# A change to a kernel

A Trainium2 kernel in Tile for eight cores. Each change is traced through the code before it is run; then its result is given, and at the end why.

## The inputs

From the reference program:

~~~python
D_MODEL = 1024
BATCH = 1
SEQ = 1024
DEPTH = 2
N_A_LAYERS = DEPTH // 2
N_B_LAYERS = DEPTH - N_A_LAYERS
GLA_HEADS = 4
GLA_DK = D_MODEL // 2
GLA_DV = D_MODEL
GLA_HK = GLA_DK // GLA_HEADS
GLA_HV = GLA_DV // GLA_HEADS
GLA_GATE_RANK = 16
GLA_GATE_NORM = 16.0
GLA_CHUNK = 64
DIFF_HEADS = 8
DIFF_HD = D_MODEL // (2 * DIFF_HEADS)
DIFF_VD = 2 * DIFF_HD
DIFF_QK = DIFF_HEADS * 2 * DIFF_HD
DIFF_V = DIFF_HEADS * DIFF_VD
Q_BLOCK = 128
ROPE_THETA = 10000.0
D_FF = 2816
CONV_WIDTH = 3
EPS = 1e-6
kernel_name = 'yoco_gla_diffattn_convffn'
_drawn_inputs = setup_float32
def setup_float32(seed: int = 0) -> dict:
    key = jax.random.key(0)
    ks = jax.random.split(key, 24)
    def nrm(k, shape, scale):
        return jax.random.normal(k, shape, jnp.float32) * scale
    def gain(k, shape):
        return 1.0 + 0.02 * jax.random.normal(k, shape, jnp.float32)
    D = D_MODEL
    return {
        'x': nrm(ks[0], (BATCH, SEQ, D), 1.0),
        'attn_norm_w': gain(ks[1], (DEPTH, D)),
        'ffn_norm_w': gain(ks[2], (DEPTH, D)),
        'gla_w_qkvg': nrm(ks[3], (N_A_LAYERS, D, 2 * GLA_DK + 2 * GLA_DV), D ** -0.5),
        'gla_w_gk1': nrm(ks[4], (N_A_LAYERS, D, GLA_GATE_RANK), D ** -0.5),
        'gla_w_gk2': nrm(ks[5], (N_A_LAYERS, GLA_GATE_RANK, GLA_DK), GLA_GATE_RANK ** -0.5),
        'gla_b_gk': nrm(ks[6], (N_A_LAYERS, GLA_DK), 0.1),
        'gla_onorm_w': gain(ks[7], (N_A_LAYERS, GLA_HV)),
        'gla_w_o': nrm(ks[8], (N_A_LAYERS, GLA_DV, D), GLA_DV ** -0.5),
        'kv_norm_w': gain(ks[9], (D,)),
        'w_kv': nrm(ks[10], (D, DIFF_QK + DIFF_V), D ** -0.5),
        'diff_w_q': nrm(ks[11], (N_B_LAYERS, D, DIFF_QK), D ** -0.5),
        'diff_lambda': nrm(ks[12], (N_B_LAYERS, 4, DIFF_HD), 0.1),
        'diff_subln_w': gain(ks[13], (N_B_LAYERS, DIFF_VD)),
        'diff_w_o': nrm(ks[14], (N_B_LAYERS, DIFF_V, D), DIFF_V ** -0.5),
        'ffn_w_in': nrm(ks[15], (DEPTH, D, 2 * D_FF), D ** -0.5),
        'ffn_conv_w': nrm(ks[16], (DEPTH, CONV_WIDTH, 2 * D_FF), CONV_WIDTH ** -0.5),
        'ffn_conv_b': nrm(ks[17], (DEPTH, 2 * D_FF), 0.02),
        'ffn_w_out': nrm(ks[18], (DEPTH, D_FF, D), D_FF ** -0.5),
        'final_norm_w': gain(ks[19], (D,)),
    }
def setup_float32(seed=0):
    import zlib
    import numpy as np
    out = dict(_drawn_inputs(seed))
    spreads = {}
    factors = {'ffn_norm_w': 2.716,
     'gla_onorm_w': 3.798,
     'kv_norm_w': 3.954,
     'diff_subln_w': 5.78,
     'final_norm_w': 2.83}
    for name, (base, spread) in spreads.items():
        noise = np.random.default_rng([zlib.crc32(name.encode()), seed]).standard_normal(out[name].shape)
        drawn = base * np.exp(spread * noise) if base else spread * noise
        out[name] = __import__('jax').numpy.asarray(drawn.astype(out[name].dtype))
    for name, factor in factors.items():
        out[name] = (out[name] * factor).astype(out[name].dtype)
    return out
def setup_inputs():
    return {k: jnp.asarray(v).astype(jnp.bfloat16) for k, v in setup_float32(0).items()}
~~~

## The kernel

This version passes the check below.

~~~python
import math
from contextlib import ExitStack
import ml_dtypes
import numpy as np
import concourse.bass as bass
from concourse import mybir
BF = mybir.dt.bfloat16
F32 = mybir.dt.float32
FR = mybir.dt.float32r
HF = mybir.dt.float16
ACTF = mybir.ActivationFunctionType
ALU = mybir.AluOpType
AX = mybir.AxisListType
G8 = [list(range(8))]
S = 1024
FF = 2816
FC = 352
TM = (128, 128, 96)
EPS = 1e-6
LAM_INIT = 0.8 - 0.6 * math.exp(-0.3 * 1)
NEG = -1e30
PIECES = ((0, 1), (1, 2), (2, 4), (4, 8))
def input_shard_spec():
    return {
        "x": (None, ("core_a", "core_b", "hbm"), None),
        "gla_w_gk2": (None, None, ("core_a", "core_b")),
        "gla_b_gk": (None, ("core_a", "core_b")),
        "gla_onorm_w": (None, "hbm"),
        "diff_w_q": (None, None, ("core_a", "core_b", "hbm")),
    }
def _consts():
    bf = ml_dtypes.bfloat16
    ident = np.eye(128, dtype=np.float32)
    negones = -np.ones((128, 128), np.float32)
    q = np.arange(128)
    mask_qk = np.where(q[None, :] > q[:, None], NEG, 0.0)
    mask_kq = mask_qk.T.copy()
    perm = np.zeros((128, 128), np.float32)
    for m in range(128):
        if m % 64 < 32:
            perm[m + 32, m] = -1.0
        else:
            perm[m - 32, m] = 1.0
    gmask = (q[:, None] <= q[None, :]).astype(np.float32)
    cm = np.concatenate([ident, negones, mask_qk, mask_kq, perm, gmask], axis=1).astype(bf)
    pos = np.arange(S, dtype=np.float32)
    inv = (10000.0 ** (-np.arange(0, 64, 2, dtype=np.float32) / 64)).astype(np.float32)
    f = pos[:, None] * inv[None, :]
    emb = np.concatenate([f, f, f, f], axis=-1)
    rope = np.concatenate([np.cos(emb).T, np.sin(emb).T], axis=1).astype(np.float32)
    return np.ascontiguousarray(cm), np.ascontiguousarray(rope)
def kernel(tc, ins, outs):
    nc = tc.nc
    with nc.allow_low_precision(reason="bf16 activations"), ExitStack() as es:
        with tc.manual_schedule(engines={mybir.EngineType.PE}):
            _body(tc, nc, ins, outs[0], es)
def _body(tc, nc, ins, out, es):
    pid = nc.sync.partition_id()
    cm_np, rope_np = _consts()
    cm_d = nc.inline_tensor(cm_np, name="cm_const")
    rope_d = nc.inline_tensor(rope_np, name="rope_const")
    V, A, P, T = nc.vector, nc.scalar, nc.gpsimd, nc.tensor
    A.preload_act_table_set("softplus")
    wp = es.enter_context(tc.tile_pool(name="wp", bufs=1))
    act = es.enter_context(tc.tile_pool(name="act", bufs=1))
    def after(dma, ins_):
        tc.add_manual_dep(dma.ins, ins_.ins.name,
                          mybir.DependencyInfo(mybir.DependencyClass.Sync, mybir.DependencyReason.DATA),
                          reason="pace load")
    def kview(ap):
        return ap.rearrange("(k p) n -> p k n", p=128)
    x_own = wp.tile([128, 1024], BF, name="x_own")
    nc.sync.dma_start(out=x_own[:], in_=ins["x"][0])
    cm = wp.tile([128, cm_np.shape[1]], BF, name="cm")
    nattn = wp.tile([128, 1024], BF, name="nattn")
    A.dma_start(out=nattn[:], in_=ins["attn_norm_w"][0:1, :].to_broadcast([128, 1024]))
    A.dma_start(out=cm[:, 0:128], in_=cm_d[:, 0:128])
    ident = cm[:, 0:128]
    negones = cm[:, 128:256]
    mask_qk = cm[:, 256:384]
    mask_kq = cm[:, 384:512]
    perm = cm[:, 512:640]
    gmask = cm[:, 640:768]
    wq_d = kview(ins["gla_w_qkvg"][0])
    hoff = (pid >> 1) * 128
    wvg = wp.tile([128, 8, 144], BF, name="wvg")
    wraw = wp.tile([128, 3, 8, 128], BF, name="wraw", tag="wqkv")
    nc.sync.dma_start(out=wvg[:, :, 128:144], in_=kview(ins["gla_w_gk1"][0]))
    nc.sync.dma_start(out=wvg[:, :, 0:128], in_=wq_d[:, :, bass.ds(pid * 128 + 1024, 128)])
    rows = wp.tile([19, 128], BF, name="rows")
    wgk2 = wp.tile([16, 128], BF, name="wgk2")
    nc.sync.dma_start(out=rows[8:9, :], in_=ins["gla_b_gk"][:, :])
    nc.sync.dma_start(out=rows[9:10, :], in_=ins["gla_onorm_w"][:, :])
    nc.sync.dma_start(out=rows[10:11, :], in_=ins["diff_subln_w"][:, :])
    nc.sync.dma_start(out=rows[0:8, :], in_=ins["attn_norm_w"][1:2, :].rearrange("l (k p) -> (l k) p", p=128))
    nc.sync.dma_start(out=rows[11:19, :], in_=ins["kv_norm_w"][:].rearrange("(k p) -> k p", p=128))
    nc.sync.dma_start(out=wgk2[:], in_=ins["gla_w_gk2"][0])
    def load_wo(src, dep=None):
        t = wp.tile([128, 8, 1024], BF, name="wo", tag="wo", bufs=1)
        v = kview(src)
        for j in range(4):
            d = nc.sync.dma_start(out=t[:, 2 * j:2 * j + 2], in_=v[:, 2 * j:2 * j + 2])
            if dep is not None:
                after(d, dep)
        return t
    def load_win(l, dep=None):
        t = wp.tile([128, 8, 2 * FC], BF, name="win", tag="win", bufs=1)
        v = kview(ins["ffn_w_in"][l])
        for j in range(2):
            for half in (1, 0):
                d = nc.sync.dma_start(out=t[:, 4 * j:4 * j + 4, half * FC:(half + 1) * FC],
                                      in_=v[:, 4 * j:4 * j + 4, bass.ds(pid * FC + half * FF, FC)])
                if dep is not None:
                    after(d, dep)
        return t
    def load_wout(l, deps=(None, None, None)):
        t = wp.tile([128, 3, 8, 1024], BF, name="wout", tag="wout", bufs=1)
        v = ins["ffn_w_out"][l].rearrange("(r q) n -> q r n", q=FC)
        def piece(j, dep=None):
            m = TM[j]
            for r in range(4):
                d = nc.sync.dma_start(out=t[0:m, j, 2 * r:2 * r + 2], in_=v[j * 128:j * 128 + m, 2 * r:2 * r + 2])
                if dep is not None:
                    after(d, dep)
        return t, piece
    crow = wp.tile([8, 2, FC], BF, name="crow")
    nrows = wp.tile([128, 2, 1024], BF, name="nrows")
    def gla_loads(dep):
        after(nc.sync.dma_start(out=wraw[:, 1], in_=wq_d[:, :, bass.ds(hoff + 512, 128)]), dep)
        after(nc.sync.dma_start(out=wraw[:, 0], in_=wq_d[:, :, bass.ds(hoff, 128)]), dep)
        after(nc.sync.dma_start(out=wraw[:, 2], in_=wq_d[:, :, bass.ds(pid * 128 + 2048, 128)]), dep)
        after(nc.sync.dma_start(out=cm[:, 128:], in_=cm_d[:, 128:]), dep)
        wo = load_wo(ins["gla_w_o"][0], dep)
        for half in range(2):
            c0 = pid * FC + half * FF
            after(nc.sync.dma_start(out=crow[0:6, half, :],
                                    in_=ins["ffn_conv_w"][:, :, bass.ds(c0, FC)].rearrange("l j c -> (l j) c")), dep)
            after(nc.sync.dma_start(out=crow[6:8, half, :], in_=ins["ffn_conv_b"][:, bass.ds(c0, FC)]), dep)
        after(nc.sync.dma_start(out=nrows[:], in_=ins["ffn_norm_w"][:, :].unsqueeze(0).to_broadcast([128, 2, 1024])), dep)
        return wo, load_win(0, dep)
    wz = wp.tile([128, 512], BF, name="wz")
    V.memset(wz[:], 0.0)
    def warm(ps_ap, n, rhs=None):
        for _ in range(n):
            T.matmul(ps_ap, wz[:, 0:128], wz[:] if rhs is None else rhs, start=True, stop=True)
    def small(name, w=1, dt=F32):
        return act.tile([128, w], dt, name=name, tag="small%d" % w, bufs=8 if w < 16 else 1)
    def f4(name, shape=(128, 1024), dt=F32):
        return act.tile(list(shape), dt, name=name, tag="f4", bufs=7)
    def b2(name, shape=(128, 1024)):
        return act.tile(list(shape), BF, name=name, tag="b2", bufs=7)
    mhalf = wp.tile([128, 8], F32, name="mhalf")
    P.memset(mhalf[:], -0.5)
    epsc = wp.tile([128, 8], F32, name="epsc")
    P.memset(epsc[:], EPS)
    ones_col = wp.tile([128, 1], BF, name="ones_col")
    V.memset(ones_col[:], 1.0)
    mark = {}
    def halves(h):
        return [x[:] for x in h] if isinstance(h, list) else [h[:, 0:512], h[:, 512:1024]]
    def rstd_halves(h, dummy=None, mid=(2, 4), then=None):
        ss = small("ss", 2)
        for half in range(2):
            junk = b2("junk")
            A.activation(junk[:, 0:512], halves(h)[half], ACTF.Square, scale=1.0 / 32,
                         accum_out=ss[:, half:half + 1])
            if dummy is not None:
                warm(dummy, mid[half], junk[:, 0:512])
        if then is not None:
            then()
        r = small("r")
        V.tensor_scalar(r[:], ss[:, 0:1], EPS, ss[:, 1:2], ALU.add, ALU.add)
        P.tensor_tensor(r[:], r[:], mhalf[:, 0:1], ALU.pow)
        return r
    def norm_allgather(h, w, dummy, pX, tail=5, pre=3, mid=(2, 4), pieces=PIECES):
        hw = f4("hw", dt=FR)
        rd = act.tile([128, 128], FR, name="rd", bufs=1)
        mine = act.tile([128, 8, 128], HF, name="mine", tag="b2", bufs=7)
        every = act.tile([128, 8, 8, 128], HF, name="every", tag="big", bufs=2)
        def weighted(half):
            hs = slice(half * 512, half * 512 + 512)
            if w is None:
                V.tensor_copy(hw[:, hs], halves(h)[half])
            else:
                V.tensor_mul(hw[:, hs], halves(h)[half], w[:, hs])
        if pre:
            warm(dummy, pre)
        with tc.manual_schedule(engines={mybir.EngineType.DVE}):
            weighted(0)
            r = rstd_halves(h, dummy, mid, lambda: weighted(1))
            V.tensor_scalar(rd[:], ident, r[:], None, ALU.mult)
        with tc.collective(replica_groups=G8, shared_outs=[every[:]], sems=len(pieces)) as cc:
            tps = []
            for n, (a, b) in enumerate(pieces):
                again = n == 2 and pieces is PIECES
                tp = tps[0] if again else pX("tp", (128, 4, 128))
                tps.append(tp)
                o = 2 if again else 0
                for k in range(a, b):
                    T.matmul(tp[:, k - a + o, :], hw[:, k * 128:(k + 1) * 128], rd[:], start=True, stop=True)
                js = slice(a, b)
                mark["mine"] = (V.tensor_copy if n % 2 == 0 else A.copy)(mine[:, js], tp[:, o:o + b - a, :])
                inc = cc.remote_dma_broadcast_einops(every[:, :, js, :], mine[:, js, :], remote_sem=cc.sems[n],
                                                     repeat="R p k t -> S p R k t")
                cc.wait_inc(cc.sems[n], inc, acquire=[every[:, :, js, :]])
        if tail:
            warm(dummy, tail)
        return every
    def mm_group(tiles, every, halves_last=False):
        first = None
        for j, (a, b) in enumerate(PIECES):
            pairs = [(x, half) for x in tiles for half in range(2)]
            if j == len(PIECES) - 1 and halves_last:
                pairs = [(x, half) for half in range(2) for x in tiles]
            for (psum, w, m), half in pairs:
                for k in range(a, b):
                    i = T.matmul(psum[0:m, half * 512:(half + 1) * 512], w[:, k, :],
                                 every[:, half * 4:(half + 1) * 4, k, :], start=(k == 0), stop=(k == 7))
                    if j == len(PIECES) - 1 and first is None:
                        first = i
        return first
    ps_es = ExitStack()
    ps = ps_es.enter_context(tc.tile_pool(name="ps0", bufs=1, space=bass.MemoryType.PSUM))
    def pA(name, shape=(128, 512), dt=F32):
        return ps.tile(list(shape), dt, name=name, tag="A", bufs=8)
    pB = pA
    vec = wp.tile([128, 19], F32, name="vec")
    cvec = wp.tile([128, 2, 3, 8], F32, name="cvec")
    nbgk = wp.tile([128, 1], F32, name="nbgk")
    def hsl(half):
        return slice(half * 512, half * 512 + 512)
    vt = act.tile([128, 8, 144], BF, name="vt")
    rmask = f4("rmask")
    dec = act.tile([128, 16], F32, name="dec")
    dk = act.tile([128, 8, 2], F32, name="dk")
    stb = act.tile([128, 8, 128], BF, name="stb")
    pay = act.tile([128, 8, 65], F32, name="pay", tag="hT0", bufs=1)
    payb = pay[:].bitcast(BF)
    bd = b2("bd", (128, 8, 128))
    with tc.manual_schedule(engines={mybir.EngineType.DVE, mybir.EngineType.Activation, mybir.EngineType.Pool}):
        kp = [pA("kp") for _ in range(2)]
        qp = [pA("qp") for _ in range(2)]
        warm(kp[0][:], 8)
        P.memset(rmask[:], 1.0)
        P.memset(rmask[:].rearrange("p (n c) -> p n c", c=64)[:, :, 0:1], 0.0)
        pieces0 = ((0, 2), (2, 4), (4, 6), (6, 8))
        every = norm_allgather(x_own, nattn, kp[0][:], pA, tail=0, pre=0, mid=(2, 2), pieces=pieces0)
        wo0, win0 = gla_loads(mark["mine"])
        vpb = pA("vpb", (128, 19), BF)
        T.transpose(vpb[:], rows[:], ident[0:19, 0:19])
        V.tensor_copy(vec[:], vpb[:])
        V.tensor_scalar(nbgk[:], vec[:, 8:9], -1.0, None, ALU.mult)
        warm(kp[0][:], 6)
        t1 = b2("t1")
        k_in = b2("k_in")
        k_end = b2("k_end")
        q_in = b2("q_in")
        q_in2 = b2("q_in2")
        sp = f4("sp")
        bcum = f4("bcum")
        eb = f4("eb")
        enb = f4("enb")
        st = act.tile([128, 8, 128], F32, name="st", tag="big", bufs=2)
        vps = [pA("vps", (128, 3, 144)) for _ in range(3)]
        def v_mm(i, a, b):
            for k in range(a, b):
                m = T.matmul(vps[i // 3][:, i % 3, :], every[:, i, k, :], wvg[:, k, :],
                             start=(k == 0 and i % 3 == 0), stop=(k == 7 and (i % 3 == 2 or i == 7)),
                             skip_group_check=True)
            return m
        def proj(psum, c, half, a, b):
            for k in range(a, b):
                T.matmul(psum[half][:], wraw[:, c, k, :], every[:, half * 4:(half + 1) * 4, k, :],
                         start=(k == 0), stop=(k == 7))
        def vcopy(eng, g, lo, hi):
            n = 3 if g < 2 else 2
            (eng.copy if eng is A else eng.tensor_copy)(vt[:, 3 * g:3 * g + n, lo:hi], vps[g][:, 0:n, lo:hi])
        def gate_t1(g):
            t1p = pB("t1p", (128, 512), BF)
            for i in range(4):
                T.transpose(t1p[0:16, i * 128:(i + 1) * 128], vt[:, 4 * g + i, 128:144], ident)
            V.tensor_copy(t1[0:16, hsl(g)], t1p[0:16, :])
        def gate_z(g):
            z = pB("z", (128, 512))
            T.matmul(z[:], wgk2[:], t1[0:16, hsl(g)], start=True, stop=True)
            A.activation(sp[:, hsl(g)], z[:], ACTF.Softplus, scale=-1.0, bias=nbgk[:])
        def scan(g):
            V.tensor_tensor_scan(bcum[:, hsl(g)], rmask[:, hsl(g)], sp[:, hsl(g)], 0.0, ALU.mult, ALU.add)
        for a, b in pieces0[:-1]:
            for i in range(8):
                v_mm(i, a, b)
        a, b = pieces0[-1]
        for i in range(8):
            v_mm(i, a, b)
            if i in (2, 5, 7):
                vcopy(V, i // 3, 128, 144)
                vcopy(A, i // 3, 0, 128)
        proj(kp, 1, 0, 0, 2)
        gate_t1(0)
        gate_t1(1)
        proj(kp, 1, 0, 2, 5)
        gate_z(0)
        gate_z(1)
        scan(0)
        scan(1)
        proj(kp, 1, 0, 5, 8)
        proj(kp, 1, 1, 0, 8)
        proj(qp, 0, 0, 0, 8)
        proj(qp, 0, 1, 0, 8)
        bl = bcum[:].rearrange("p (n c) -> p n c", c=64)[:, :, 63]
        A.activation(dec[:], bl, ACTF.Exp, scale=-1.0 / 16)
        A.activation(dk[:, :, 1], dec[:].rearrange("p (i o) -> p i o", o=2)[:, :, 1], ACTF.Copy)
        d2 = dec[:].rearrange("p (i o) -> p i o", o=2)
        V.tensor_mul(dk[:, :, 0], d2[:, :, 0], d2[:, :, 1])
        for half in range(2):
            A.activation(enb[:, hsl(half)], bcum[:, hsl(half)], ACTF.Exp, scale=1.0 / 16)
            A.activation(eb[:, hsl(half)], bcum[:, hsl(half)], ACTF.Exp, scale=-1.0 / 16)
        def kend(half, eng):
            hs = hsl(half)
            eng.tensor_mul(k_end[:, hs].rearrange("p (n c) -> p n c", c=64),
                         k_in[:, hs].rearrange("p (n c) -> p n c", c=64),
                         dk[:, 4 * half:4 * half + 4, :].rearrange("p i o -> p (i o)").unsqueeze(2).to_broadcast([128, 8, 64]))
        def qpart(half, part=None):
            hs = hsl(half)
            def v4(ap):
                return ap[:, hs].rearrange("p (i o c) -> p i o c", o=2, c=64)
            for o in range(2):
                if part not in (None, o):
                    continue
                V.scalar_tensor_tensor(v4(q_in2 if o == 0 else q_in)[:, :, o, :],
                                       qp[half][:].rearrange("p (i o c) -> p i o c", o=2, c=64)[:, :, o, :], 128.0 ** -0.5,
                                       v4(eb)[:, :, o, :], ALU.mult, ALU.mult)
            if part in (None, 2):
                P.tensor_mul(v4(q_in2)[:, :, 1, :], v4(q_in)[:, :, 1, :],
                         dec[:, 8 * half:8 * half + 8].rearrange("p (i o) -> p i o", o=2)[:, :, 0:1]
                         .to_broadcast([128, 4, 64]))
        def ke_xpose(half):
            tp = pB("ketp", (128, 4, 128), BF)
            for j in range(4):
                i = 4 * half + j
                T.transpose(tp[:, j, :], k_end[:, i * 128:(i + 1) * 128], ident)
            A.copy(keT[:, 4 * half:4 * half + 4], tp[:])
        def scores(half):
            sps = pB("sps", (128, 4, 128))
            for j in range(4):
                t0 = (4 * half + j) * 128
                T.matmul(sps[0:64, j, :], k_in[:, t0:t0 + 64], q_in2[:, t0:t0 + 128], start=True, stop=True)
                T.matmul(sps[64:128, j, 0:64], k_in[:, t0 + 64:t0 + 128], q_in2[:, t0:t0 + 64], start=True, stop=True)
                T.matmul(sps[64:128, j, 64:128], k_in[:, t0 + 64:t0 + 128], q_in[:, t0 + 64:t0 + 128], start=True, stop=True)
            return sps
        def mask(half, sps):
            bs = slice(4 * half, 4 * half + 4)
            V.tensor_mul(bd[:, bs, :], sps[:], gmask.unsqueeze(1).to_broadcast([128, 4, 128]))
        def contrib(half):
            cps = pB("cps", (128, 4, 128))
            for j in range(4):
                i = 4 * half + j
                if i < 7:
                    T.matmul(cps[:, j, :], keT[:, i, :], vt[:, i, 0:128], start=True, stop=True)
            return cps
        def state(half, j, cps):
            i = 4 * half + j
            if i == 0:
                V.tensor_copy(st[:, 1, :], cps[:, 0, :])
            else:
                V.scalar_tensor_tensor(st[:, i + 1, :], st[:, i, :], dk[:, i, 0:1], cps[:, j, :], ALU.mult, ALU.add)
            A.copy(stb[:, i + 1, :], st[:, i + 1, :])
        def gates_out(half):
            A.activation(gr[:, hsl(half)], gp[half][:], ACTF.Silu)
        def out_half(half, dummy):
            op = pA("op")
            for j in range(4):
                i = 4 * half + j
                T.matmul(op[:, j * 128:(j + 1) * 128], vt[:, i, 0:128], bd[:, i, :], start=True, stop=(i == 0))
                if i > 0:
                    T.matmul(op[:, j * 128:(j + 1) * 128], stb[:, i, :], q_in2[:, i * 128:(i + 1) * 128],
                             start=False, stop=True)
            hs = hsl(half)
            A.activation(sq[:, hs], op[:], ACTF.Square)
            V.scalar_tensor_tensor(payb[:, 4 * half:4 * half + 4, 0:128], op[:].rearrange("p (s t) -> p s t", t=128),
                                   vec[:, 9:10], gr[:, hs].rearrange("p (s t) -> p s t", t=128), ALU.mult, ALU.mult)
            return dummy
        def out_ss(half, dummy):
            ssp = pB("ssp", (128, 4))
            warm(dummy[:], 2)
            for j in range(4):
                i = 4 * half + j
                T.matmul(ssp[:, j:j + 1], sq[:, i * 128:(i + 1) * 128], ones_col[:], start=True, stop=True)
            V.tensor_copy(pay[:, 4 * half:4 * half + 4, 64:65], ssp[:].unsqueeze(2))
        for half in range(2):
            V.tensor_mul(k_in[:, hsl(half)], kp[half][:], enb[:, hsl(half)])
            kend(half, V if half == 0 else P)
        gr = f4("gr")
        sq = b2("sq")
        keT = b2("keT", (128, 8, 128))
        gp = [pA("gp"), pA("gp")]
        def g_mm(half, ks):
            for k in ks:
                T.matmul(gp[half][:], wraw[:, 2, k, :], every[:, half * 4:(half + 1) * 4, k, :],
                         start=(k == 0), stop=(k == 7))
        g_mm(0, range(8))
        ke_xpose(0)
        g_mm(1, range(0, 4))
        c0 = contrib(0)
        qpart(0)
        ke_xpose(1)
        s0 = scores(0)
        g_mm(1, range(4, 8))
        gates_out(0)
        state(0, 0, c0)
        qpart(1, 0)
        state(0, 1, c0)
        qpart(1, 1)
        state(0, 2, c0)
        qpart(1, 2)
        state(0, 3, c0)
        c1 = contrib(1)
        s1 = scores(1)
        state(1, 0, c1)
        mask(0, s0)
        state(1, 1, c1)
        mask(1, s1)
        state(1, 2, c1)
        gates_out(1)
        wps0 = pA("wps")
        out_half(0, wps0)
        warm(wps0[:], 2)
        out_half(1, wps0)
        out_ss(0, wps0)
        out_ss(1, wps0)
        warm(wps0[:], 7)
    wout0, wout0_piece = load_wout(0)
    ps_es.close()
    ps_es = ExitStack()
    ps = ps_es.enter_context(tc.tile_pool(name="ps0b", bufs=1, space=bass.MemoryType.PSUM, reuse_waits="tile"))
    def pA(name, shape=(128, 512), dt=F32):
        return ps.tile(list(shape), dt, name=name, tag="A", bufs=8)
    ys = [pA("y") for _ in range(6)]
    h1p = [pA("h1p") for _ in range(2)]
    warm(ys[0][:], 4)
    rx = act.tile([128, 8, 65], F32, name="rx", tag="hx0", bufs=1)
    with tc.collective(replica_groups=G8, shared_outs=[rx[:]], sems=1) as cc:
        inc = cc.remote_dma_broadcast_einops(rx[:], pay[:], remote_sem=cc.sems[0], rearrange="R p S f -> S p R f")
        cc.wait_inc(cc.sems[0], inc, acquire=[rx[:]])
    cvp = h1p[0][:].bitcast(BF)[:, 0:48].rearrange("p (a b c) -> p a b c", a=2, b=3)
    for half in range(2):
        for t in range(3):
            T.transpose(cvp[0:TM[t], half, t, :], crow[:, half, t * 128:t * 128 + TM[t]], ident[0:8, 0:8])
    V.tensor_copy(cvec[:, :, 0:2], cvp[:, :, 0:2])
    V.tensor_copy(cvec[0:96, :, 2], cvp[0:96, :, 2])
    rxb = rx[:].bitcast(BF)
    s4 = small("s4", 4)
    dgs = f4("dgs", (128, 4, 128), FR)
    ysb = act.tile([128, 4, 1024], FR, name="ysb", tag="big", bufs=2)
    ssr = rx[:, :, 64].rearrange("p (h o) -> p h o", o=2)
    with tc.manual_schedule(engines={mybir.EngineType.DVE, mybir.EngineType.Activation}):
        V.tensor_add(s4[:], ssr[:, :, 0], ssr[:, :, 1])
        V.tensor_scalar(s4[:], s4[:], 1.0 / 256, EPS, ALU.mult, ALU.add)
        P.tensor_tensor(s4[:], s4[:], mhalf[:, 0:4], ALU.pow)
        for h in range(4):
            for half in range(2):
                n = 2 * h + half
                if n >= 6:
                    ys.append(pA("y"))
                hs = slice(half * 512, half * 512 + 512)
                for kk in range(2):
                    i = T.matmul(ys[n][:], rxb[:, 2 * h + kk, 0:128], wo0[:, 2 * h + kk, hs], start=(kk == 0),
                                 stop=(kk == 1))
                    if n == 0 and kk == 0:
                        wout0_piece(0, i)
                (V.tensor_copy if half else A.copy)(ysb[:, h, hs], ys[n][:])
            if h == 1:
                V.tensor_mul(dgs[:], ident.unsqueeze(1).to_broadcast([128, 4, 128]),
                             s4[:].unsqueeze(2).to_broadcast([128, 4, 128]))
        for half in range(2):
            hs = slice(half * 512, half * 512 + 512)
            T.matmul(h1p[half][:], ident, x_own[:, hs], start=True, stop=False)
        for h in range(4):
            for half in range(2):
                hs = slice(half * 512, half * 512 + 512)
                T.matmul(h1p[half][:], dgs[:, h, :], ysb[:, h, hs], start=False, stop=(h == 3))
    ps_es.close()
    ps_es = ExitStack()
    ps = ps_es.enter_context(tc.tile_pool(name="ps0c", bufs=1, space=bass.MemoryType.PSUM, reuse_waits="tile"))
    def pA(name, shape=(128, 1024), dt=F32):
        return ps.tile(list(shape), dt, name=name, tag="A", bufs=4)
    def ffn(l, h, win, load_out, mid=None):
        first = pA("up")
        every = norm_allgather(h, nrows[:, l], first[:, 0:512], pA)
        if isinstance(h, list):
            hp = h
            h = act.tile([128, 1024], F32, name="h1", tag="h", bufs=2)
            for half in range(2):
                A.copy(h[:, half * 512:half * 512 + 512], hp[half][:])
        hT = [act.tile([128, 8, 128], BF, name="hT%d" % t, tag="hT%d" % t, bufs=1) for t in range(3)]
        P.memset(hT[2][TM[2]:128], 0.0)
        hx = [act.tile([128, 8, 128], BF, name="hx%d" % t, tag="hx%d" % t, bufs=1) for t in range(3)]
        ups = {}
        def up(half, t):
            ups[half, t] = first if (half, t) == (1, 0) else pA("up")
            c0 = half * FC + t * 128
            return ups[half, t], win[:, :, c0:c0 + TM[t]], TM[t]
        def cv(half, kind, t):
            return cvec[0:TM[t], half, t, (6 + l if kind == 3 else 3 * l + kind):(6 + l if kind == 3 else 3 * l + kind) + 1]
        gs = {}
        def conv(half, t, n=1):
            u = ups[half, t]
            m = TM[t]
            c = f4("c")
            if half == 1:
                gs[t] = f4("g")
            w = 1024 // n
            for b in range(n):
                lo, hi = b * w, (b + 1) * w
                A.activation(c[0:m, lo:hi], u[0:m, lo:hi], ACTF.Identity, bias=cv(half, 3, t), scale=cv(half, 2, t))
                for d in (1, 2):
                    l0 = max(lo, d)
                    V.scalar_tensor_tensor(c[0:m, l0:hi], u[0:m, l0 - d:hi - d], cv(half, 2 - d, t), c[0:m, l0:hi],
                                           ALU.mult, ALU.add)
                if half == 1:
                    A.activation(gs[t][0:m, lo:hi], c[0:m, lo:hi], ACTF.Silu)
                else:
                    V.tensor_mul(hT[t][0:m].rearrange("p a b -> p (a b)")[:, lo:hi], c[0:m, lo:hi], gs[t][0:m, lo:hi])
        def send(t):
            with tc.collective(replica_groups=G8, shared_outs=[hx[t][:]], sems=1) as cc:
                inc = cc.remote_dma_broadcast_einops(hx[t][:], hT[t][:], remote_sem=cc.sems[0],
                                                     rearrange="R p S f -> S p R f")
                cc.wait_inc(cc.sems[0], inc, acquire=[hx[t][:]])
        got = mm_group([up(1, 0), up(0, 0), up(1, 1)], every)
        wout = load_out(got)
        conv(1, 0)
        conv(0, 0)
        send(0)
        conv(1, 1)
        mm_group([up(0, 1)], every)
        conv(0, 1)
        send(1)
        mm_group([up(1, 2)], every)
        conv(1, 2)
        mm_group([up(0, 2)], every)
        conv(0, 2, n=2)
        send(2)
        yp = [pA("yp", (128, 512)) for _ in range(2)]
        warm(yp[0][:], 3)
        h2 = act.tile([128, 1024], F32, name="h2", tag="h", bufs=2)
        def out_mm(t, r, half):
            hs = slice(half * 512, half * 512 + 512)
            return T.matmul(yp[half][:], hx[t][0:TM[t], r, :], wout[0:TM[t], t, r, hs], start=(t == 0 and r == 0),
                     stop=(t == 2 and r == 7))
        for t in range(2):
            for r in range(8):
                for half in range(2):
                    out_mm(t, r, half)
        for half in range(2):
            hs = slice(half * 512, half * 512 + 512)
            for r in range(8):
                i = out_mm(2, r, half)
                if mid is not None and r == 0 and half == 0:
                    mid(i)
            V.tensor_add(h2[:, hs], yp[half][:], h[:, hs])
        return h2
    wkvq = wp.tile([128, 3, 8, 128], BF, name="wkvq", tag="wqkv")
    rope = []
    lamp = wp.tile([128, 4, 64], BF, name="lamp")
    def ffn0_loads(dep):
        wout0_piece(1, dep)
        wout0_piece(2, dep)
        wkv_d = kview(ins["w_kv"])
        after(nc.sync.dma_start(out=wkvq[:, 0], in_=wkv_d[:, :, bass.ds(pid * 128, 128)]), dep)
        after(nc.sync.dma_start(out=wkvq[:, 1], in_=wkv_d[:, :, bass.ds(pid * 128 + 1024, 128)]), dep)
        after(nc.sync.dma_start(out=wkvq[:, 2], in_=kview(ins["diff_w_q"][0])), dep)
        after(nc.sync.dma_start(out=lamp[:], in_=ins["diff_lambda"][0].unsqueeze(0).to_broadcast([128, 4, 64])), dep)
        return wout0
    def rope_loads(dep):
        for a in range(2):
            rope.append(f4("rope"))
            after(nc.sync.dma_start(out=rope[a][:], in_=rope_d[:, a * 1024:(a + 1) * 1024]), dep)
    h2 = ffn(0, h1p, win0, ffn0_loads, rope_loads)
    for k in range(8):
        P.tensor_scalar(wkvq[:, 0, k], wkvq[:, 0, k], vec[:, 11 + k:12 + k], 1.0, ALU.mult, ALU.mult)
        P.tensor_scalar(wkvq[:, 1, k], wkvq[:, 1, k], vec[:, 11 + k:12 + k], 1.0, ALU.mult, ALU.mult)
        P.tensor_scalar(wkvq[:, 2, k], wkvq[:, 2, k], vec[:, k:k + 1], 1.0, ALU.mult, ALU.mult)
    ps_es.close()
    ps_es = ExitStack()
    ps = ps_es.enter_context(tc.tile_pool(name="psq", bufs=1, space=bass.MemoryType.PSUM, reuse_waits="tile"))
    def pB(name, shape=(128, 512), dt=F32):
        return ps.tile(list(shape), dt, name=name, tag="B", bufs=4)
    first_b = pB("first_b")
    warm(first_b[:], 1)
    kps = [ps.tile([128, 512], F32, name="kps", tag="A", bufs=4) for _ in range(2)]
    qps = [ps.tile([128, 512], F32, name="qps", tag="A", bufs=4) for _ in range(2)]
    every = norm_allgather(h2, None, kps[0][:], pB)
    got = None
    raws, t1s = {}, {}
    def raw(p, scale, half):
        raws[half, scale] = b2("raw")
        A.activation(raws[half, scale][:, 0:512], p[half][:], ACTF.Copy, scale=scale)
    def qk_mm(p, c, half, a, b):
        for k in range(a, b):
            i = T.matmul(p[half][:], wkvq[:, c, k, :], every[:, half * 4:(half + 1) * 4, k, :],
                         start=(k == 0), stop=(k == 7))
        return i
    def rot_mm(scale, half, rot):
        T.matmul(rot[:], perm, raws[half, scale][:, 0:512], start=True, stop=True)
        return rot
    for j, (a, b) in enumerate(PIECES[:-1]):
        for half in range(2):
            qk_mm(kps, 0, half, a, b)
            qk_mm(qps, 2, half, a, b)
    a, b = PIECES[-1]
    got = qk_mm(kps, 0, 0, a, b)
    qk_mm(qps, 2, 0, a, b)
    raw(kps, 1.0, 0)
    raw(qps, 0.125, 0)
    qk_mm(kps, 0, 1, a, b)
    rots0 = [rot_mm(1.0, 0, pB("rot")), None]
    qk_mm(qps, 2, 1, a, b)
    rots0[1] = rot_mm(0.125, 0, pB("rot"))
    wo1 = load_wo(ins["diff_w_o"][0], got)
    win1 = load_win(1, got)
    wout1, wout1_piece = load_wout(1)
    for j in range(3):
        wout1_piece(j, got)
    fnw = wp.tile([128, 1024], BF, name="fnw")
    after(nc.sync.dma_start(out=fnw[:], in_=ins["final_norm_w"][:].unsqueeze(0).to_broadcast([128, 1024])), got)
    lprod = small("lprod", 128)
    V.tensor_mul(lprod[:].rearrange("p (a b) -> p a b", a=2), lamp[:, 0::2, :], lamp[:, 1::2, :])
    lsum = small("lsum", 2)
    V.tensor_reduce(lsum[:], lprod[:].rearrange("p (a b) -> p a b", a=2), AX.X, ALU.add)
    lexp = small("lexp", 2)
    A.activation(lexp[:], lsum[:], ACTF.Exp)
    nlam = wp.tile([128, 1], F32, name="nlam")
    V.tensor_sub(nlam[:], lexp[:, 1:2], lexp[:, 0:1])
    V.tensor_scalar(nlam[:], nlam[:], -LAM_INIT, None, ALU.add)
    subw = wp.tile([128, 1], F32, name="subw")
    V.tensor_scalar(subw[:], vec[:, 10:11], 1.0 - LAM_INIT, None, ALU.mult)
    kT = act.tile([128, 1024], BF, name="kT", tag="hT0", bufs=1)
    qT = act.tile([128, 1024], BF, name="qT", tag="hT2", bufs=1)
    vext = act.tile([128, 8, 129], BF, name="vext", tag="hx2", bufs=1)
    pay2 = act.tile([128, 8, 128], BF, name="pay2", tag="hT1", bufs=1)
    order = [1, 0, 2, 3, 4, 5, 6, 7]
    hand = {mybir.EngineType.DVE, mybir.EngineType.Activation, mybir.EngineType.Pool}
    vt4 = [None, None]
    def rope_a(p, scale, half):
        hs = slice(half * 512, half * 512 + 512)
        t1s[half, scale] = f4("rt1")
        V.scalar_tensor_tensor(t1s[half, scale][:, 0:512], p, scale, rope[0][:, hs], ALU.mult, ALU.mult)
    def rope_b(scale, half, rot):
        hs = slice(half * 512, half * 512 + 512)
        V.tensor_mul(t1s[half, scale][:, 512:1024], rot[:], rope[1][:, hs])
    def rope_c(scale, half, dst, eng):
        hs = slice(half * 512, half * 512 + 512)
        t = t1s[half, scale]
        eng.tensor_add(dst[:, hs], t[:, 0:512], t[:, 512:1024])
    def vproj(i, pool=None):
        g = i // 4
        if i % 4 == 0:
            vt4[g] = pB("vps") if pool is None else pool.tile([128, 512], F32, name="vps", tag="O", bufs=2)
        for k in range(8):
            T.matmul(vt4[g][:, (i % 4) * 128:(i % 4) * 128 + 128], every[:, i, k, :], wkvq[:, 1, k, :],
                     start=(k == 0), stop=(k == 7))
        if i % 4 == 3:
            A.copy(vext[:, 4 * g:4 * g + 4, 0:128], vt4[g][:].rearrange("p (a b) -> p a b", a=4))
    mxs, Os, ocs, rs = {}, {}, {}, {}
    def units(qb):
        nk = qb + 1
        return [(0, min(4, nk))] + ([(4, nk)] if nk > 4 else [])
    def do_S(qb):
        qs = slice(qb * 128, qb * 128 + 128)
        un = units(qb)
        mx = small("mx", 4)
        for ci, (b0, b1) in enumerate(un):
            w = (b1 - b0) * 128
            s_ps = psx.tile([128, 2, 512], F32, name="s_ps", tag="ST", bufs=3)
            last = b1 == qb + 1
            for c in range(2):
                cp = slice(64 * c, 64 * c + 64)
                T.matmul(s_ps[:, c, 0:w], qT[cp, qs], kT[cp, b0 * 128:b1 * 128], start=True, stop=not last)
            if last:
                for c in range(2):
                    T.matmul(s_ps[:, c, w - 128:w], ident, mask_qk, start=False, stop=True)
            V.tensor_reduce(mx[:, 2 * ci:2 * ci + 2], s_ps[:, :, 0:w], AX.X, ALU.max)
        if len(un) == 2:
            V.tensor_max(mx[:, 0:2], mx[:, 0:2], mx[:, 2:4])
        dg = act.tile([128, 2, 128], BF, name="dg", bufs=3)
        (P if len(un) == 2 else V).tensor_mul(dg[:], ident.unsqueeze(1).to_broadcast([128, 2, 128]),
                                              mx[:, 0:2].unsqueeze(2).to_broadcast([128, 2, 128]))
        mxs[qb] = dg
    def do_T(qb, b0, b1):
        qs = slice(qb * 128, qb * 128 + 128)
        w = b1 - b0
        dg = mxs[qb]
        t_ps = psx.tile([128, 2, 4, 128], F32, name="t_ps", tag="ST", bufs=3)
        for c in range(2):
            T.matmul(t_ps[:, c, 0:w, :], negones, dg[:, c].unsqueeze(1).to_broadcast([128, w, 128]),
                     start=True, stop=False)
        for kb in range(b0, b1):
            ks = slice(kb * 128, kb * 128 + 128)
            for c in range(2):
                cp = slice(64 * c, 64 * c + 64)
                T.matmul(t_ps[:, c, kb - b0, :], kT[cp, ks], qT[cp, qs], start=False,
                         stop=(kb == b1 - 1 and kb != qb))
        if b1 == qb + 1:
            for c in range(2):
                T.matmul(t_ps[:, c, w - 1, :], ident, mask_kq, start=False, stop=True)
        pT = act.tile([128, 2, 4, 128], BF, name="pT", tag="b2", bufs=7)
        A.activation(pT[:, :, 0:w, :], t_ps[:, :, 0:w, :], ACTF.Exp)
        return pT
    def do_AV(qb, b0, b1, pT):
        if b0 == 0:
            Os[qb] = psx.tile([128, 2, 129], F32, name="o_ps", tag="O", bufs=2)
        o_ps = Os[qb]
        last = b1 == qb + 1
        for c in range(2):
            for kb in range(b0, b1):
                T.matmul(o_ps[:, c, :], pT[:, c, kb - b0, :], vext[:, kb, :],
                         start=(kb == 0 and c == 0), stop=(last and c == 1 and kb == b1 - 1),
                         skip_group_check=True)
        if last:
            rho = small("rho", 2)
            V.reciprocal(rho[:, 0:1], o_ps[:, 1, 128:129])
            V.scalar_tensor_tensor(rho[:, 0:1], o_ps[:, 0, 128:129], nlam[:], rho[:, 0:1], ALU.mult, ALU.mult)
            oc = act.tile([128, 128], F32, name="oc", bufs=4)
            V.tensor_copy(oc[:], o_ps[:, 0, 0:128])
            V.scalar_tensor_tensor(oc[:], o_ps[:, 1, 0:128], rho[:, 0:1], oc[:], ALU.mult, ALU.add)
            V.tensor_scalar(rho[:, 1:2], o_ps[:, 0, 128:129], EPS ** 0.5, None, ALU.mult)
            ocs[qb] = (oc, rho)
    def fin_b(qb):
        oc, rho = ocs[qb]
        jk = act.tile([128, 128], BF, name="jk", bufs=2)
        r = small("ra")
        if qb == order[7]:
            V.scalar_tensor_tensor(jk[:], oc[:], 1.0 / 128, oc[:], ALU.mult, ALU.mult, accum_out=r[:])
        else:
            A.activation(jk[:], oc[:], ACTF.Square, scale=128.0 ** -0.5, accum_out=r[:])
        V.scalar_tensor_tensor(r[:], rho[:, 1:2], rho[:, 1:2], r[:], ALU.mult, ALU.add)
        P.tensor_tensor(r[:], r[:], mhalf[:, 0:1], ALU.pow)
        rs[qb] = r
    def fin_c(qb):
        on = act.tile([128, 128], BF, name="on", bufs=4)
        A.activation(on[:], ocs[qb][0][:], ACTF.Copy, scale=rs[qb][:])
        ocs[qb] = on
    def fin_d(qb):
        onT = psx.tile([128, 128], BF, name="onT", tag="O", bufs=2)
        T.transpose(onT[:], ocs[qb][:], ident)
        A.activation(pay2[:, qb, :], onT[:], ACTF.Copy, scale=subw[:])
    with tc.manual_schedule(engines=hand):
        V.memset(vext[:, :, 128:129], 1.0)
        rope_a(kps[0][:], 1.0, 0)
        rope_a(qps[0][:], 0.125, 0)
        rope_b(1.0, 0, rots0[0])
        rope_b(0.125, 0, rots0[1])
        rope_c(1.0, 0, kT, P)
        rope_c(0.125, 0, qT, V)
        raw1 = f4("raw1")
        A.copy(raw1[:, 0:512], kps[1][:])
        A.activation(raw1[:, 512:1024], qps[1][:], ACTF.Copy, scale=0.125)
        for i in range(4):
            vproj(i)
        ps_es.close()
        ps_es = ExitStack()
        psx = ps_es.enter_context(tc.tile_pool(name="ps1", bufs=1, space=bass.MemoryType.PSUM, reuse_waits="tile"))
        raw1b = b2("raw1b")
        A.copy(raw1b[:], raw1[:])
        do_S(order[0])
        t1s[1, 1.0], t1s[1, 0.125] = f4("rt1"), f4("rt1")
        P.tensor_mul(t1s[1, 1.0][:, 0:512], raw1[:, 0:512], rope[0][:, 512:1024])
        P.tensor_mul(t1s[1, 0.125][:, 0:512], raw1[:, 512:1024], rope[0][:, 512:1024])
        pend, fin = None, []
        def second_half():
            for n, (scale, dst) in enumerate(((1.0, kT), (0.125, qT))):
                rot = psx.tile([128, 512], F32, name="rot1", tag="O", bufs=2)
                T.matmul(rot[:], perm, raw1b[:, n * 512:(n + 1) * 512], start=True, stop=True)
                rope_b(scale, 1, rot)
                rope_c(scale, 1, dst, P if n == 0 else V)
        for n, qb in enumerate(order):
            if n + 1 < 8:
                do_S(order[n + 1])
            if n == 0:
                second_half()
            if n == 2:
                for i in range(4, 8):
                    vproj(i, psx)
            un = units(qb)
            for u, (b0, b1) in enumerate(un):
                pT = do_T(qb, b0, b1)
                if u == 0 and n >= 3:
                    fin_d(order[n - 3])
                if pend is not None:
                    do_AV(*pend)
                pend = (qb, b0, b1, pT)
            if n >= 1:
                fin_b(order[n - 1])
            if n >= 2:
                fin_c(order[n - 2])
        do_AV(*pend)
        dm = psx.tile([128, 2, 512], F32, name="dm", tag="ST", bufs=3)
        fin_d(order[5])
        fin_c(order[6])
        fin_b(order[7])
        fin_d(order[6])
        warm(dm[:, 0], 7)
        fin_c(order[7])
        fin_d(order[7])
    ps_es.close()
    ps_es = ExitStack()
    ps = ps_es.enter_context(tc.tile_pool(name="ps2", bufs=1, space=bass.MemoryType.PSUM, reuse_waits="tile"))
    def pA(name, shape=(128, 1024), dt=F32):
        return ps.tile(list(shape), dt, name=name, tag="A", bufs=4)
    rx2 = act.tile([128, 8, 128], BF, name="rx2", tag="hx1", bufs=1)
    with tc.collective(replica_groups=G8, shared_outs=[rx2[:]], sems=1) as cc:
        inc = cc.remote_dma_broadcast_einops(rx2[:], pay2[:], remote_sem=cc.sems[0], rearrange="R p S f -> S p R f")
        cc.wait_inc(cc.sems[0], inc, acquire=[rx2[:]])
    wps = [pA("wps1", (128, 512)) for _ in range(2)]
    warm(wps[0][:], 6)
    h3 = act.tile([128, 1024], F32, name="h3", tag="h", bufs=2)
    for half in range(2):
        hs = slice(half * 512, half * 512 + 512)
        for k in range(8):
            T.matmul(wps[half][:], rx2[:, k, :], wo1[:, k, hs], start=(k == 0), stop=(k == 7))
        V.tensor_add(h3[:, hs], wps[half][:], h2[:, hs])
    h4 = ffn(1, h3, win1, lambda dep: wout1)
    r = rstd_halves(h4)
    fin = b2("fin")
    fe = act.tile([128, 8, 1024], BF, name="fe", tag="big", bufs=2)
    ov = out[0].rearrange("(r p) f -> p r f", p=128)
    with tc.collective(replica_groups=G8, shared_outs=[fe[:]], sems=4) as cc:
        for j in range(4):
            js = slice(j * 256, j * 256 + 256)
            V.scalar_tensor_tensor(fin[:, js], h4[:, js], r[:], fnw[:, js], ALU.mult, ALU.mult)
            inc = cc.remote_dma_broadcast_einops(fe[:, :, js], fin[:, js], remote_sem=cc.sems[j],
                                                 repeat="R p f -> S p R f")
            cc.wait_inc(cc.sems[j], inc, acquire=[fe[:, :, js]])
            (nc.sync if j % 2 == 0 else nc.scalar).dma_start(out=ov[:, :, js], in_=fe[:, :, js])
    ps_es.close()
~~~

## The check

Each version is built for the chip and then run in the instruction-level simulator with its race detector on. The run must end, and the outputs must be finite and agree with the reference within bounds. A version can fail by a data race, a semaphore race, a deadlock, NaN or inf, wrong values, a read of memory that it has not written, or a refusal by the build. The simulator fills memory that was never written with NaN and refuses most reads of bytes that still belong to an earlier tile. Tile gives a tile its slot at its first write; tiles of one tag take their slots in the order in which the code first writes them, while other ready work may be reordered; a deadlock over slots is found when the kernel is built.

## Change 1, to the kernel above

~~~diff
--- before.py
+++ after.py
@@ -4,6 +4,7 @@
 import numpy as np
 import concourse.bass as bass
 from concourse import mybir
+from concourse.libnrt import PhysicalAddress, get_dma_mask_from_physical, logical_to_physical_core_id
 BF = mybir.dt.bfloat16
 F32 = mybir.dt.float32
 FR = mybir.dt.float32r
@@ -824,12 +825,21 @@
     fin = b2("fin")
     fe = act.tile([128, 8, 1024], BF, name="fe", tag="big", bufs=2)
     ov = out[0].rearrange("(r p) f -> p r f", p=128)
+    cols = [slice(j * 256, j * 256 + 256) for j in range(4)]
+    for js in cols:
+        V.scalar_tensor_tensor(fin[:, js], h4[:, js], r[:], fnw[:, js], ALU.mult, ALU.mult)
     with tc.collective(replica_groups=G8, shared_outs=[fe[:]], sems=4) as cc:
-        for j in range(4):
-            js = slice(j * 256, j * 256 + 256)
-            V.scalar_tensor_tensor(fin[:, js], h4[:, js], r[:], fnw[:, js], ALU.mult, ALU.mult)
-            inc = cc.remote_dma_broadcast_einops(fe[:, :, js], fin[:, js], remote_sem=cc.sems[j],
-                                                 repeat="R p f -> S p R f")
-            cc.wait_inc(cc.sems[j], inc, acquire=[fe[:, :, js]])
-            (nc.sync if j % 2 == 0 else nc.scalar).dma_start(out=ov[:, :, js], in_=fe[:, :, js])
+        for arm in tc.SwitchCoreId([mybir.EngineType.Pool], n=512):
+            rank = arm.logical % 8
+            phys = [logical_to_physical_core_id(arm.logical - rank + c, arm.node_id_4, trn_type="TRN2") for c in range(8)]
+            to = PhysicalAddress.from_phys(phys[0])
+            masks = [get_dma_mask_from_physical(p, phys[0]) for p in phys]
+            for js, sem in zip(cols, cc.sems):
+                cc.remote_dma(fe[:, rank, js], fin[:, js], remote_sem=sem, pid=to.pnc, routing_id=to.rid,
+                              dma_engine_mask=masks[rank])
+            if rank == 0:
+                for js, sem in zip(cols, cc.sems):
+                    cc.wait_inc(sem, sum(m.bit_count() for m in masks), acquire=[fe[:, :, js]])
+    for j, js in enumerate(cols):
+        (nc.sync if j % 2 == 0 else nc.scalar).dma_start(out=ov[:, :, js], in_=fe[:, :, js])
     ps_es.close()
~~~

### Trace

1. The diff, hunk by hunk.
 - Import hunk: adds `PhysicalAddress`, `get_dma_mask_from_physical` and `logical_to_physical_core_id`. No buffer is touched.
 - Product hunk: the four `V.scalar_tensor_tensor(fin[:, js], ...)` move in front of the collective. They touch `fin` (tag `b2`), `h4`, `r` and `fnw`, over columns 0:256, 256:512, 512:768 and 768:1024.
 - Send hunk: `remote_dma_broadcast_einops(fe[:, :, js], fin[:, js], ...)` becomes, inside a per-core switch on Pool, `cc.remote_dma(fe[:, rank, js], fin[:, js], ...)`, addressed by `to`. It touches `fe` (tag `big`, bufs=2) and `cc.sems[0..3]`.
 - Wait hunk: `cc.wait_inc` with `acquire=[fe[:, :, js]]` now sits under `if rank == 0:`.
 - Output hunk: the four `dma_start(out=ov[:, :, js], in_=fe[:, :, js])` move after the collective and outside the switch.

2. Products. Trip 0 writes `fin[:, 0:256]`, trip 2 `fin[:, 512:768]` and trip 3 `fin[:, 768:1024]`. The operands keep their names: `h4` is returned by `ffn(1, ...)`, `r` by `rstd_halves(h4)`, and `fnw` is loaded earlier under `fnw = wp.tile`. All are SBUF operands on VectorE. The sends read `fin` afterwards, and Tile tracks that dependency. This closes.

3. Source names and shapes. `cols` holds four slices and `cc.sems` has four entries (`sems=4`), so `zip` makes four pairs. `fe[:, rank, js]` is [128, 256] and `fin[:, js]` is [128, 256]. Row `rank` of `fe` goes to output rows rank*128..rank*128+127 through `ov = out[0].rearrange("(r p) f -> p r f", p=128)`. That matches the input split of `x`, where each core holds 128 of the 1024 rows. The placement is right at the destination.

4. Who is the destination? `to = PhysicalAddress.from_phys(phys[0])`, and `phys[0]` is built from `arm.logical - rank + 0`.
 - Logical core 0: rank 0, base 0, so `to` is core 0.
 - Logical core 3: rank 3, base 0, so `to` is core 0.
 - Logical core 7: rank 7, base 0, so `to` is core 0.
 All 8 senders, rank 0 among them, therefore target rank 0's `fe`. No trip names `phys[1]` through `phys[7]` as a destination; those values are used only to form the masks. The old call carried `repeat="R p f -> S p R f"`, a broadcast to every core.

5. Does the count at rank 0 add up? Per semaphore, the arrivals come from 8 senders, each using `masks[rank]`. The wait is `sum(m.bit_count() for m in masks)`, the sum of the engines in those masks. The Trainium skill says each participating engine's last descriptor adds one to a semaphore. It also says HWDGE has the sequencer write the rest up to 16. It does not give the count for a masked remote DMA. If the count is one per mask engine, the wait equals the total of all eight senders and can be met only when all have landed. The body of `remote_dma` is not printed, so the point stays on that assumption.

6. Are the four semaphores separate per column block? Pair j uses `cols[j]` and `cc.sems[j]` in both loops, so senders for block 1 cannot satisfy the wait for block 0. At ranks 1 to 7 nothing increments or waits on these semaphores in the printed lines, so no wait there can hang. This closes both a deadlock and a mixed wait in these lines.

7. What do the output DMAs read on rank 0? Trip 0 reads `fe[:, :, 0:256]`, which is rows 0..7 of the gather, after the acquire of the same range on `cc.sems[0]`. The later blocks are likewise matched by acquires. Tile orders the SP and ACT DMAs behind the tracked access to `fe`. At rank 0 the bytes are written.

8. What do the same DMAs read on rank 3? The line `for j, js in enumerate(cols):` is outside both `for arm in tc.SwitchCoreId` and `if rank == 0:`, so rank 3 issues all four as well. Who wrote rank 3's `fe`? By step 4 no remote send reaches it. Rank 3's own send goes to core 0. No engine instruction or local DMA has `fe` as an output. Hence all 16 KiB per partition of `fe` (8 × 1024 × 2 bytes) is unwritten on that core.

9. What lies in those bytes? Tiles of tag `big`, in order of first write, are: `every` of the GLA norm, `st`, `ysb`, `every` of `ffn(0)`, `every` of the QK norm, `every` of `ffn(1)`, and `fe`. With two slots, `fe` succeeds an earlier tile, by alternation the QK norm's `every`, an HF tile of 8 × 8 × 128 × 2 = 16384 bytes. The sizes coincide, so the slot holds another tile's data everywhere. The check refuses most reads of bytes that still belong to an earlier tile. If the slot were instead marked as fresh, it would be a read of memory never written.

10. Could the shared_outs declaration stand for a write on ranks 1 to 7? `shared_outs=[fe[:]]` gives the tile a place in the dependency tracking and moves no bytes. The only acquire is under `if rank == 0:`, so ranks 1 to 7 reach the output DMA without an arrival. The finding stays, and it does not hang on timing.

11. Could only core 0's output count? The lines that collect `out` are not printed. Even so, the DMA on the other seven cores is executed and its source is unwritten there, so the read itself is what the simulator meets.

12. Ranking. The certain fault on every schedule is `in_=fe[:, :, js]` on ranks 1 to 7, with no writer of `fe` on those cores. Less certain is a builder objection to the masked remote DMA or to an acquire in one arm only; the printed lines do not show one. Should the read be let through, those cores' outputs would hold stale values or NaN. The forecast is a refused read of stale or unwritten bytes at the output DMA.

Verdict before the run: it reads memory that it has not written, or goes out of bounds (chance of passing: 14 in 100).

### Result

The version read memory that it had not written, or went out of bounds.

~~~text
concourse.bass_interp.WorkerFailure: Worker process crashed during simulation: 3 (exit code 1), 4 (exit code 1), 6 (exit code 1), 7 (exit code 1), 8 (exit code 1)
Worker 3 raised RuntimeError: Attempt to read data for sbuf tensor fe_1954 (id: 214) accessed memory that's potentially conflicting with
- every_939 (line 180, id: 89)
(The other workers' errors are in this exception's `raised`, and on stderr.)
~~~

## Why change 1 failed

Another version passed the same check. Against the failing version:

~~~diff
--- before.py
+++ after.py
@@ -829,7 +829,7 @@
     for js in cols:
         V.scalar_tensor_tensor(fin[:, js], h4[:, js], r[:], fnw[:, js], ALU.mult, ALU.mult)
     with tc.collective(replica_groups=G8, shared_outs=[fe[:]], sems=4) as cc:
-        for arm in tc.SwitchCoreId([mybir.EngineType.Pool], n=512):
+        for arm in tc.SwitchCoreId([mybir.EngineType.Pool, mybir.EngineType.SP], n=512):
             rank = arm.logical % 8
             phys = [logical_to_physical_core_id(arm.logical - rank + c, arm.node_id_4, trn_type="TRN2") for c in range(8)]
             to = PhysicalAddress.from_phys(phys[0])
@@ -840,6 +840,5 @@
             if rank == 0:
                 for js, sem in zip(cols, cc.sems):
                     cc.wait_inc(sem, sum(m.bit_count() for m in masks), acquire=[fe[:, :, js]])
-    for j, js in enumerate(cols):
-        (nc.sync if j % 2 == 0 else nc.scalar).dma_start(out=ov[:, :, js], in_=fe[:, :, js])
+                    nc.sync.dma_start(out=ov[:, :, js], in_=fe[:, :, js])
     ps_es.close()
~~~

The four sends all go to one core. `to = PhysicalAddress.from_phys(phys[0])` names rank 0's core in every arm, and `cc.remote_dma(fe[:, rank, js], fin[:, js], ...)` has no other destination. Nothing on ranks 1 to 7 writes `fe`, yet the loop after the switch, `dma_start(out=ov[:, :, js], in_=fe[:, :, js])`, runs on every core.

After the join that DMA waits for the largest total over the arms, and the join pads the other arms up to it. On ranks 1 to 7 the wait therefore passes with no data. The DMA then reads bytes that still belong to an older tile of tag `big`. The message names `every_939`; which of the `every` tiles that is, it does not say.

In the passing kernel `remote_dma_broadcast_einops` with `repeat=` filled `fe` on every core.

The repair moves the DMA under `if rank == 0:` and adds `mybir.EngineType.SP` to the switch, so that `nc.sync` is in the arm. It removes the read, a cure. The rule, no read of an earlier tile's bytes, is the checker's. A chip has no such refusal: seven cores would send stale bytes to `out` (not run). Whether that would spoil the compared result is not shown, since the repaired version issues no write of `out` from those cores and passes.

The trace in hindsight. Step 4 found the single destination and step 8 the unguarded DMA; these decided it. Step 6 is false in "nothing increments or waits on these semaphores": the output DMA after the join waits on ranks 1 to 7 too, for a total that the join pads, which is why no hang follows. The other numbers hold: 8 × 1024 × 2 and 8 × 8 × 128 × 2 are both 16384 bytes.

Step 5 assumed one count per mask engine, its body left out; the repaired version keeps that wait and passes, so in the simulator the total is reached. Step 12's possible builder objection is settled too: the masked send and the acquire in one arm remain in the passing version. Step 9's alternation of slots stays a guess.

To carry over. When a broadcast becomes a gather to one core, check that every later read of the gathered tile is confined to that core; a wait declared in one arm is padded at the join and proves no data elsewhere.
